# A change to a kernel

A Trainium2 kernel in Tile. Each change is traced through the code before it is run; then its result is given, and at the end why.

## The inputs

From the reference program:

~~~python
D_MODEL = 1024
BATCH = 1
SEQ = 256
DEPTH = 2
DEC_BATCH = 1
DEC_SEQ = 1024
PAST_LEN = 512
GRID_W = 64
HEAD_DIM = 64
N_Q_HEADS = 8
N_KV_HEADS = 2
Q_PER_KV = N_Q_HEADS // N_KV_HEADS
ATTN_W = N_Q_HEADS * HEAD_DIM
KV_W = N_KV_HEADS * HEAD_DIM
Q_BLOCK = 128
ROPE_THETA = 10000.0
ATTN_SCALE = HEAD_DIM ** -0.5
HY_W = 512
HY_SHORT = 3
HY_BANDS = 16
HY_EMB = 2 * HY_BANDS + 1
HY_FH = 64
HY_DECAY_MIN = math.log(100.0) / 1.5
HY_DECAY_MAX = math.log(100.0) / 0.3
LRU_W = 512
LRU_BLOCKS = 8
LRU_BS = LRU_W // LRU_BLOCKS
LRU_CONV = 4
LRU_C = 8.0
D_MIX = ATTN_W + HY_W + LRU_W
PROJ_SIZES = (ATTN_W, KV_W, KV_W, ATTN_W, HY_W, HY_W, HY_W, HY_W, LRU_W, LRU_W)
D_PROJ = sum(PROJ_SIZES)
PROJ_SPLITS = tuple(int(s) for s in np.cumsum(PROJ_SIZES)[:-1])
EPS = 1e-6
F32 = jnp.float32
kernel_name = 'hymba_flow_hybrid_step'
~~~

The reference program's inputs, by name, type and shape:

~~~text
x_prompt: float32 [1, 256, 1024]
x_sample: float32 [1, 1024, 1024]
cache_k: float32 [1, 2, 512, 2, 64]
cache_v: float32 [1, 2, 512, 2, 64]
state_lru: float32 [1, 2, 2, 512]
c: float32 [1, 1024]
c_ctx: float32 [1024]
norm_g: float32 [2, 1024]
w_ada: float32 [2, 1024, 3072]
b_ada: float32 [2, 3072]
w_in: float32 [2, 1024, 4352]
q_norm_g: float32 [2, 64]
k_norm_g: float32 [2, 64]
hy_short_w: float32 [2, 3, 1536]
hy_short_b: float32 [2, 1536]
hy_filt_w1: float32 [2, 33, 64]
hy_filt_b1: float32 [2, 64]
hy_filt_w2: float32 [2, 64, 64]
hy_filt_b2: float32 [2, 64]
hy_filt_w3: float32 [2, 64, 1024]
hy_filt_freq: float32 [2, 2, 64]
hy_filt_decay: float32 [2, 1024]
hy_bias: float32 [2, 512]
lru_conv_w: float32 [2, 4, 512]
lru_conv_b: float32 [2, 512]
lru_wa: float32 [2, 2, 8, 64, 64]
lru_ba: float32 [2, 2, 512]
lru_wx: float32 [2, 2, 8, 64, 64]
lru_bx: float32 [2, 2, 512]
lru_lambda: float32 [2, 2, 512]
w_out: float32 [2, 1536, 1024]
final_g: float32 [1024]
~~~

## The kernel

This version passes the check below. Parts that the changes do not touch are left out, as marked.

~~~python
import math
from contextlib import ExitStack
import numpy as np
import concourse.bass as bass
import concourse.tile as tile
from concourse import mybir
from concourse._compat import with_exitstack
F32 = mybir.dt.float32
F16 = mybir.dt.float16
AF = mybir.ActivationFunctionType
ALU = mybir.AluOpType
AX = mybir.AxisListType
ADD, SUB, MUL, MAX, MIN = ALU.add, ALU.subtract, ALU.mult, ALU.max, ALU.min
P = 128
DEPTH = 2
D = 1024
NL = 1024
NP = 256
T = NL + NP
PAST = 512
NK = PAST + NL + NP
GAP = 1026
W5 = 1288
CH = ((0, 512), (512, 512), (1024, 256))
KT = 8
NMIX = 12
SW = 256.0
SH = 16.0
ISU = 1.0 / (SW * SH)
EPS = 1e-6
MAGIC = 12582912.0
MSC = 16.0
PSH = 8.0 * 12.0 * math.log(2.0)
TWO_PI_HI = 6.28125
TWO_PI_LO = 2.0 * math.pi - 6.28125
# ... lines 36 to 38 left out
TILES = (["k", "v"] + [f"q{h}{g}" for g in range(2) for h in "ab"] + [f"ga{i}" for i in range(4)]
         + [f"hy{n}{i}" for n in "0123" for i in range(4)] + [f"lx{i}" for i in range(4)]
         + [f"gl{i}" for i in range(4)])
TIDX = {n: i for i, n in enumerate(TILES)}
PRM = {}
SPLIT = (("AG", "GV", "AG", "AV", "GG", "AG"), ("VG", "AV", "VG", "VV", "AG", "VV"))
WENG = {"l": "G", "h": "G", "k": "G", "v": "G", "q": "G", "g": "G", "o": "G"}
BUFS = {"h": 8, "f": 4, "a": 8, "y": 8, "by": 6, "ld": 4, "bn": 4, "ba": 2, "wr": 2, "wh": 6, "acc": 2, "s": 2, "o": 2, "m": 2}
R_FS, R_FS1, R_H0, R_H1, R_FM, N_G = 2.0, 3.0, 2.0, 3.0, 1.2, (4, 2)
R_L, R_L3 = 2.2, 1.6
LAST = 2
CE = "V"
XE, SE = "GVVV", "GVG"
QE, BE = "V", "VVVVGGGGGG"
HLO = ((1, 3), (1, 2, 3))
def _prm(name, n):
    PRM[name] = (sum(v[1] for v in PRM.values()), n)
# ... lines 56 to 58 left out
NPRM = sum(v[1] for v in PRM.values())
@with_exitstack
def hybrid_step(ctx, tc, xT, cT, w_ada, w_in, w_out, prm, fpk, w1, w2, w3, decay, ck, cv, wlru,
# ... lines 62 to 64 left out
    cp = ctx.enter_context(tc.tile_pool(name="cp", bufs=1))
    sp = ctx.enter_context(tc.tile_pool(name="sp", bufs=1))
    wp = ctx.enter_context(tc.tile_pool(name="wp", bufs=2))
    sm = ctx.enter_context(tc.tile_pool(name="sm", bufs=2))
    ps = ctx.enter_context(tc.tile_pool(name="ps", bufs=2, space=bass.MemoryType.PSUM))
    dr = ctx.enter_context(tc.tile_pool(name="dr", bufs=1, space=bass.MemoryType.DRAM))
    V, A, G, PE = nc.vector, nc.scalar, nc.gpsimd, nc.tensor
    uid = [0]
    ENG = {"V": V, "G": G}
    def nm(s):
        uid[0] += 1
        return f"{s}_{uid[0]}"
    def S(tag, shape=(P, W5), dt=F32):
        return sp.tile(list(shape), dt, tag=tag, name=nm(tag), bufs=BUFS[tag])
    def Y():
        return S("y", (P, 4, 256))
    def B(tag, shape=(P, 512), dt=F32):
        return S(tag, shape, dt)
    def PS(tag, shape=(P, 512)):
        return ps.tile(list(shape), F32, tag=tag, name=nm(tag), bufs=BUFS[tag])
    def load(dst, src):
        return nc.sync.dma_start(dst, src)
    def stt(out, a, s, b, o0=MUL, o1=ADD, eng=None):
        (eng or V).scalar_tensor_tensor(out, a, s, b, o0, o1)
    def tt(out, a, b, op, eng=None):
        (eng or V).tensor_tensor(out, a, b, op)
    def act(out, a, f, scale=1.0, bias=0.0):
        A.activation(out, a, f, bias=bias, scale=scale)
    def weave(main, *sides):
        have = [0.0] * len(sides)
        for _ in main:
            for i, (g, rate) in enumerate(sides):
                have[i] += rate
                while have[i] >= 1.0:
                    have[i] -= 1.0
                    next(g, None)
    def drain(*gens):
        for g in gens:
            for _ in g:
                pass
    def chain(*gens):
        for g in gens:
            yield from g
    def const(name, shape, src, dt=F32):
        t = cp.tile(list(shape), dt, name=name)
        load(t, src)
        return t
    eps_t = cp.tile([P, 1], F32, name="eps_t")
    V.memset(eps_t, EPS)
    lr_sp = cp.tile([P, DEPTH, 2, 8], F32, name="lr_sp")
    ninv = cp.tile([P, DEPTH, 2, 4], F32, name="ninv")
    Hd = dr.tile([DEPTH, P, 2560], F16, name="Hd")
    modv = cp.tile([P, DEPTH, 24, 2], F32, name="modv")
    sh_t = cp.tile([P, DEPTH, 8, 2], F32, name="sh_t")
    sc_t = cp.tile([P, DEPTH, 8, 2], F32, name="sc_t")
    gt_t = cp.tile([P, DEPTH, 8, 2], F32, name="gt_t")
    fin_t = cp.tile([P, 8], F32, name="fin_t")
    hba = cp.tile([P, DEPTH, 16], F32, name="hba")
    Hl = dr.tile([DEPTH, 2, 8, P, 2, 256], F32, name="Hl")
    Hp = dr.tile([DEPTH, 2, 2, P, 2, 256], F32, name="Hp")
    Xs = dr.tile([KT, P, T], F32, name="Xs")
    Qd = dr.tile([2, 2, 2, P, T], F16, name="Qd")
    Md = dr.tile([8, P, 2, T], F16, name="Md")
    k1 = [cp.tile([P, NK], F16, name=f"k1{g}") for g in range(2)]
    k2 = [cp.tile([P, NK], F16, name=f"k2{g}") for g in range(2)]
    va = [cp.tile([P, NK // P, 2, 65], F16, name=f"va{g}") for g in range(2)]
# ... lines 131 to 134 left out
    def pv(l, name, i=0):
        o, n = PRM[name]
        return pr[:, l, o + i:o + i + 1]
    def pvs(l, name):
        o, n = PRM[name]
        return pr[:, l, o:o + n]
    def small_params():
        V.tensor_scalar(fin_t, pvs(0, "final"), -0.5, None, MUL)
        for l in range(DEPTH):
            o = PRM["qga"][0]
            V.tensor_scalar(pr[:, l, o:o + 3], pr[:, l, o:o + 3], -0.5, None, MUL)
            V.tensor_scalar(hba[:, l, :], pr[:, l, PRM["ba"][0]:PRM["ba"][0] + 16], 0.5, None, MUL)
            e = sm.tile([P, 8], F32, name=nm("e"), tag="e0")
            y = sm.tile([P, 8], F32, name=nm("y"), tag="e1")
            y2 = sm.tile([P, 8], F32, name=nm("y2"), tag="e2")
            z = sm.tile([P, 8], F32, name=nm("z"), tag="e3")
            lam = pvs(l, "lam")
            act(e, lam, AF.Abs)
            act(e, e, AF.Exp, scale=-1.0)
            V.tensor_scalar(y, e, 2.0, None, ADD)
            V.reciprocal(y, y)
            tt(y, y, e, MUL)
            tt(y2, y, y, MUL)
            V.memset(z, 1.0 / 23.0)
            for n in range(21, 0, -2):
                tt(z, z, y2, MUL)
                V.tensor_scalar(z, z, 1.0 / n, None, ADD)
            tt(z, z, y, MUL)
            V.tensor_scalar(y, lam, -1.0, 0.0, MUL, MAX)
            stt(z, z, 2.0, y)
            V.tensor_scalar(lr_sp[:, l, 0], z, -4.0, None, MUL)
            V.tensor_scalar(lr_sp[:, l, 1], z, 4.0, None, MUL)
    def hidden_load():
        w12 = B("ld", (P, 2, P))
        w1_t, w2_t = w12[:33, 0], w12[:, 1]
        load(w1_t, w1)
        load(w2_t, w2)
        ft = [S("a") for _ in range(3)]
        for i, t in enumerate(ft):
            n = min(1024, 2560 - 1024 * i)
            load(t[:33, :n], feats[:, 1024 * i:1024 * i + n])
        return w1_t, w2_t, ft
    def filter_hidden(keep, w1_t, w2_t, ft):
        fbias = sm.tile([P, 8], F32, name="fbias", tag="e0")[:, 0:2]
        tt(fbias, fp[:, 0:2], fp[:, 2:4], MUL)
        ts = [S("h") for _ in range(5)]
        rhs = [ft[c // 2][:33, 512 * (c % 2):512 * (c % 2) + 512] for c in range(5)]
        for st, wt in ((0, w1_t), (1, w2_t)):
            for c, t in enumerate(ts):
                y, k = t[:, :512], t[:, 512:1024]
                p = PS("m")
                PE.matmul(p, wt, rhs[c], start=True, stop=True)
                act(y, p, AF.Identity, scale=fp[:, 2 + st:3 + st], bias=fbias[:, st:st + 1])
                G.tensor_scalar(k, y, 1.0 / (2.0 * math.pi), MAGIC, MUL, ADD)
                G.tensor_scalar(k, k, 1.0, -MAGIC, MUL, ADD)
            for c, t in enumerate(ts):
                y, k = t[:, :512], t[:, 512:1024]
                stt(y, k, -TWO_PI_HI, y)
                stt(y, k, -TWO_PI_LO, y)
                ENG[CE].tensor_scalar(y, y, 3.1415925, -3.1415925, MIN, MAX)
                act(k, y, AF.Sin)
                rhs[c] = k
        for c, t in enumerate(ts):
            hs = B("by" if c < 2 else "ld", (P, 2, 512), F16)
            act(hs[:, 0], rhs[c], AF.Copy, scale=SH)
            stt(hs[:, 1], rhs[c], SH, hs[:, 0], MUL, SUB)
            keep.append(hs)
    def keep_hidden(keep):
        for c, hs in enumerate(keep):
            for l in range(DEPTH):
                load(Hd[l, :, 512 * c:512 * c + 512].rearrange("(x r) c -> r x c", x=2), hs[64 * l:64 * l + 64])
    def butterfly16(u, v, gs):
# ... lines 207 to 231 left out
        s = Y()
        tt(s[:, 0:2], u0[:, 0:2], u1[:, 0:2], ADD, ENG[BE[0]])
        tt(s[:, 2:4], u0[:, 2:4], u1[:, 2:4], ADD, ENG[BE[1]])
        yield
        tt(u0[:, 0:2], u0[:, 0:2], u1[:, 0:2], SUB, ENG[BE[2]])
        tt(u0[:, 2:4], u0[:, 2:4], u1[:, 2:4], SUB, ENG[BE[3]])
        yield
        d, t = u0, u1
        tt(t[:, 0:2], s[:, 0:2], s[:, 2:4], ADD, ENG[BE[4]])
        tt(s[:, 2:4], s[:, 0:2], s[:, 2:4], SUB, ENG[BE[5]])
        yield
        tt(s[:, 0], t[:, 0], t[:, 1], ADD, ENG[BE[6]])
        tt(s[:, 1], t[:, 0], t[:, 1], SUB, ENG[BE[7]])
        gs.update({0: (s[:, 0], s[:, 1]), 4: (s[:, 2], s[:, 3])})
        tt(t[:, 2], d[:, 1], d[:, 3], SUB, ENG[BE[8]])
        tt(t[:, 3], d[:, 1], d[:, 3], ADD, ENG[BE[9]])
        yield
        stt(d[:, 1], t[:, 2], C45, d[:, 0])
# ... lines 250 to 253 left out
    def pairs16(u, v):
        gs, n = {}, 0
        bf = butterfly16(u, v, gs)
        for q in (1, 7, 3, 5, 0, 4, 2, 6):
            while q not in gs or (n < 6 and q in (7, 3, 5)):
                if next(bf, 0) == 0:
                    break
                n += 1
                yield None
                if q in gs:
                    break
            yield q, gs[q]
    def spectrum(g, q, src):
        cn = B("ld", (P, 4, P))
        n = 4 if q == 0 else 3
        load(cn[:, :n], src[q, :, :n])
        m = (0, 1, 2, 3) if q == 0 else (0, 1, 1, 2)
        x = PS("m", (P, 2, 256))
        for o in range(2):
            PE.matmul(x[:, o], cn[:, m[2 * o]], g[0], start=True, stop=False)
            PE.matmul(x[:, o], cn[:, m[2 * o + 1]], g[1], start=False, stop=True)
        return x
    def filter_spectra(l):
        rows = slice(64 * l, 64 * l + 64)
        for hf in range(2):
            wr = B("by", (P, 2, 256))
            for x in range(2):
                load(wr[64 * x:64 * x + 64],
                     w3[rows].rearrange("p (w c) -> p w c", w=2)[:, :, 256 * hf:256 * hf + 256])
            w3_t = B("by", (P, 2, 2, 256), F16)
            act(w3_t[:, 0], wr, AF.Copy, scale=SW)
            stt(w3_t[:, 1], wr, SW, w3_t[:, 0], MUL, SUB)
            dec = B("by", (P, 2, 256))
            load(dec, bass.AP(tensor=decay.tensor, offset=decay.offset + l * 1024 + 256 * hf,
                              ap=[[0, P], [512, 2], [1, 256]]))
            for kind in (1, 0):
                nb = (16, 4)[kind]
                base = (0, 2048)[kind]
                F = [Y() for _ in range(nb // 4)]
                for b4 in range(nb // 4):
                    E = Y()
                    hd = B("ld", (P, 512), F16)
                    load(hd, Hd[l, :, base + 512 * b4:base + 512 * b4 + 512])
                    for j4 in range(4):
                        j = 4 * b4 + j4
                        bw = int(j >= nb // 2)
                        if j4 % 2 == 0:
                            p = PS("m", (P, 2, 256))
                        for x in range(2):
                            PE.matmul(p[:, j4 % 2], hd[:, P * j4:P * j4 + P], w3_t[:, x, bw],
                                      start=(x == 0), stop=(x == 1))
                        act(E[:, j4], dec[:, bw], AF.Exp, scale=ngt[:, 16 * kind + j:16 * kind + j + 1])
                        if j4 % 2 == 1:
                            tt(F[b4][:, j4 - 1:j4 + 1], p, E[:, j4 - 1:j4 + 1], MUL)
                            yield
                    if b4 == nb // 8 and nb == 16:
                        V.memset(F[b4][0:1, 0], 0.0)
                    if nb == 4:
# ... lines 312 to 318 left out
                tt(ac[:, 0], ac[:, 0], ac[:, 1], ADD)
                p = PS("m", (P, 2, 256))
                for i in range(2):
                    PE.matmul(p[:, 0, 2 * i:2 * i + 2], ac[:, 0, P * i:P * i + P], ones[:, :2], start=True, stop=True)
# ... lines 323 to 344 left out
                for step in gs:
# ... lines 346 to 350 left out
                    h = B("by", (P, 2, 256))
                    act(h, x, AF.Copy)
                    load((Hl, Hp)[kind][l, hf, q], h)
                    yield
    def ada(l):
        sc = cp.tile([P, KT, 2], F32, name=f"silu_c{l}") if l == 0 else ada.sc
        if l == 0:
            ada.sc = sc
            th = sm.tile([P, KT, 2], F32, name="th_c")
            act(th, cT_t, AF.Tanh, scale=0.5)
            V.tensor_scalar(th, th, 0.5, 0.5, MUL, ADD)
            tt(sc, th, cT_t, MUL)
        W = 1024 if l == 0 else 512
        for c in range(3072 // W):
            if l == 0:
                p = [PS("s"), PS("s")]
            else:
                p = [PS("acc")]
            for k in range(KT):
                wt = Y().rearrange("p a b -> p (a b)") if l == 0 else B("bn")
                load(wt[:, :W], w_ada[l, k, :, W * c:W * c + W])
                for i, pi in enumerate(p):
                    PE.matmul(pi[:2], sc[:, k], wt[:, 512 * i:512 * i + 512], start=(k == 0), stop=(k == KT - 1))
            for i, pi in enumerate(p):
                row = B("ba" if l == 0 else "bn")
                V.tensor_copy(row[:2, :512], pi[:2])
                pt = PS("o" if l == 0 else "acc")
                for j in range(4):
                    PE.transpose(pt[:, 2 * j:2 * j + 2], row[:2, P * j:P * j + P], ident[:2, :2])
                o = W // P * c + 4 * i
                b = pr[:, l, PRM["b_ada"][0] + o:PRM["b_ada"][0] + o + 4]
                tt(modv[:, l, o:o + 4], pt[:, :8].rearrange("p (a b) -> p a b", b=2),
                   b[:, :, None].to_broadcast([P, 4, 2]), ADD)
            if (c + 1) * W == 2048:
                ada_in(l)
            yield
        V.tensor_scalar(gt_t[:, l], modv[:, l, 16:24], 1.0 / SW, None, MUL)
    def ada_in(l):
        V.tensor_scalar(sh_t[:, l], modv[:, l, 0:8], SH, None, MUL)
        g = pvs(l, "norm_g")
        V.tensor_scalar(sc_t[:, l], modv[:, l, 8:16], 1.0, -0.5 * SH, ADD, MUL)
        tt(sc_t[:, l], sc_t[:, l], g[:, :, None].to_broadcast([P, 8, 2]), MUL)
    def rstd_m2(out, ss, n):
        t = rstd_ln(ss, n)
        act(t, t, AF.Exp, scale=-0.5)
        rstd_newton(out, ss, n, t)
    def rstd_ln(ss, n):
        t = B("bn")[:, :ss.shape[-1]]
        act(t, ss, AF.Ln, scale=1.0 / n, bias=eps_t)
        return t
    def rstd_newton(out, ss, n, t):
        y = B("bn")[:, :ss.shape[-1]]
        V.tensor_scalar(y, ss, 1.0 / n, EPS, MUL, ADD)
        tt(y, y, t, MUL)
        tt(y, y, t, MUL)
        stt(out, y, -3.0, t, ADD, MUL)
    class Squares:
        def __init__(self):
            self.acc = {c0: B("by") for c0, n in CH}
        def at(self, c0, n):
            return self.acc[c0][:, :n]
        def add(self, i, x, c0, n, eng):
            d = self.at(c0, n)
            if i == 0:
                act(d, x, AF.Square)
            else:
                sq = B("bn")[:, :n]
                act(sq, x, AF.Square)
                tt(d, d, sq, ADD, eng)
        def rstd_all(self, chunks):
            p, t = {}, {}
            for c0, n in chunks:
                p[c0] = PS("m")[:, :n]
                PE.matmul(p[c0], ones, self.at(c0, n), start=True, stop=True)
            for c0, n in chunks:
                t[c0] = rstd_ln(p[c0], D)
            for c0, n in chunks:
                act(t[c0], t[c0], AF.Exp, scale=-0.5)
            for c0, n in chunks:
                rstd_newton(self.at(c0, n), p[c0], D, t[c0])
                yield c0, n, self.at(c0, n)
        def rstd(self, c0, n):
            p = PS("m")
            PE.matmul(p[:, :n], ones, self.at(c0, n), start=True, stop=True)
            r = B("bn")
            rstd_m2(r[:, :n], p[:, :n], D)
            return r[:, :n]
    def make_h(l, h, xs, c0, n):
        s = 0 if c0 < NL else 1
        for i in range(KT):
            x = xs[i][:, c0:c0 + n]
            hi, lo = h[i][:, 0, c0:c0 + n], h[i][:, 1, c0:c0 + n]
            if l == 0:
                act(hi, x, AF.Identity, scale=sc_t[:, l, i, s:s + 1], bias=sh_t[:, l, i, s:s + 1])
                V.tensor_scalar(x, x, sc_t[:, l, i, s:s + 1], sh_t[:, l, i, s:s + 1], MUL, ADD)
            else:
                act(hi, x, AF.Copy)
            tt(lo, x, hi, SUB, V if i % 4 in HLO[l] else G)
    def h_tiles():
        return [S("h", (P, 2, W5), F16) for _ in range(KT)]
    def split_w(src, eng):
        raw = wp.tile([P, 512], F32, tag="wr", name=nm("wr"), bufs=BUFS["wr"])
        load(raw, src)
        hi = wp.tile([P, 512], F16, tag="wh", name=nm("wh"), bufs=BUFS["wh"])
        lo = wp.tile([P, 512], F16, tag="wl", name=nm("wl"), bufs=BUFS["wh"])
        if eng == "V":
            act(hi, raw, AF.Copy, scale=SW)
            stt(lo, raw, SW, hi, MUL, SUB)
        else:
            G.tensor_scalar(raw, raw, SW, 0.0, MUL, ADD)
            act(hi, raw, AF.Copy)
            tt(lo, raw, hi, SUB, G)
        return hi, lo
    class Weights:
        def __init__(self):
            self.todo, self.done, self.live = [], {}, []
            for l in range(DEPTH):
                hy = lambda i: [f"hy{n}{i}" for n in (2, 1, 0, 3)]
                names = [f"l{x}{i}" for i in range(4) for x in ("x", "g")]
                names = [n.replace("lg", "gl") for n in names]
                names += hy(0) + hy(1) + ["k", "v", "qa0", "qb0"] + hy(2) + hy(3) + ["qa1", "qb1"]
                names += [f"ga{i}" for i in range(4)] + list(range(KT))
                self.todo += [(l, n) for n in names]
            self.cap = BUFS["wh"]
        def pull(self, need=None):
            while self.todo:
                l, n = self.todo[0]
                size = 3 if isinstance(n, int) else 2
                if need not in self.done and need is not None:
                    pass
                elif sum(x[1] for x in self.live) + size > self.cap:
                    break
                self.todo.pop(0)
                self.live.append(((l, n), size))
                if isinstance(n, int):
                    v = [split_w(w_out[l, n, :, 512 * i:512 * i + 512], WENG["o"]) for i in (1, 2, 0)]
                else:
                    v = [split_w(w_in[l, TIDX[n], :, 512 * i:512 * i + 512], WENG[n[0]]) for i in range(2)]
                self.done[l, n] = v
        def get(self, l, n):
            self.pull((l, n))
            return self.done[l, n]
        def free(self, l, n):
            self.live = [x for x in self.live if x[0] != (l, n)]
            self.pull()
    W = Weights()
    def proj(w, h, c0, n):
        acc = PS("acc")
        for k in range(KT):
            for j, (wi, x) in enumerate(((0, 0), (0, 1), (1, 0))):
                PE.matmul(acc[:, :n], w[k // 4][wi][:, P * (k % 4):P * (k % 4) + P], h[k][:, x, c0:c0 + n],
                          start=(k == 0 and j == 0), stop=(k == KT - 1 and j == 2))
        return acc[:, :n]
    def inproj_steps(l, name, h, evac):
        w = W.get(l, name)
        for c0, n in CH:
            a = proj(w, h, c0, n)
            if c0 == NL:
                W.free(l, name)
            evac(c0, n, a)
            yield
    def raw_chunk(t, acc, n):
        act(t[:, :n], acc, AF.Copy, scale=ISU)
        return t[:, :n]
    def plain(dst):
        return lambda c0, n, a: act(dst[:, c0:c0 + n], a, AF.Copy, scale=ISU)
    def padded(dst):
        G.memset(dst[:, 0:1], 0.0)
        G.memset(dst[:, 1025:1027], 0.0)
        G.memset(dst[:, 1283:1285], 0.0)
        return lambda c0, n, a: act(dst[:, c0 + 1 + 2 * (c0 >= NL):c0 + 1 + 2 * (c0 >= NL) + n], a, AF.Copy, scale=ISU)
    def gated(dst):
        def f(c0, n, a):
            d = dst[:, c0:c0 + n]
            act(d, a, AF.Tanh, scale=0.5 * ISU)
            stt(d, d, 1.0, a, ADD, MUL)
        return f
    GS = 0.5 * ISU
    def conv(u, taps, bias):
        t = S("a")
        for a, b, o in ((0, NL, 0), (NL, T, GAP - NL)):
            act(t[:, a:b], u[:, a + o:b + o], AF.Identity, scale=taps[0], bias=bias)
            for j in range(1, len(taps)):
                stt(t[:, a:b], u[:, a + o + j:b + o + j], taps[j], t[:, a:b])
        return t
    def mix_split(m):
        mx = S("a", (P, 2, W5), F16)
        act(mx[:, 0, :T], m[:, :T], AF.Copy)
        tt(mx[:, 1, :T], m[:, :T], mx[:, 0, :T], SUB, G)
        return mx
    def park(i, m):
        for c0, n in CH:
            t = B("ba", (P, 2, 512), F16)
            act(t[:, 0, :n], m[:, c0:c0 + n], AF.Copy)
            tt(t[:, 1, :n], m[:, c0:c0 + n], t[:, 0, :n], SUB, G)
            load(Md[i, :, :, c0:c0 + n], t[:, :, :n])
    def lru_in(l, i, h, out):
        u, gate = S("f"), S("f")
        out.append((u, gate))
        wu, wg = W.get(l, f"lx{i}"), W.get(l, f"gl{i}")
        eu, eg = padded(u), gated(gate)
        for c0, n in CH:
            a = proj(wu, h, c0, n)
            if c0 == NL:
                W.free(l, f"lx{i}")
            eu(c0, n, a)
            yield
            a = proj(wg, h, c0, n)
            if c0 == NL:
                W.free(l, f"gl{i}")
            eg(c0, n, a)
            yield
    def lru_post(l, i, out):
        u, gate = out[i]
        xc = conv(u, [pv(l, "lw", 4 * i + j) for j in range(4)], pv(l, "lb", i))
        wt = B("ld", (P, 4, P))
        load(wt, wlru[l, i])
        yield
        st = []
        for d in range(2):
            ta, ti = S("a"), S("a")
            for c0, n in CH:
                for z, dst, bo_ in ((0, ta, 4 * d + i), (1, ti, 8 + 4 * d + i)):
                    p = PS("s")
                    PE.matmul(p[:, :n], wt[:, 2 * d + z], xc[:, c0:c0 + n], start=True, stop=True)
                    act(dst[:, c0:c0 + n], p[:, :n], AF.Tanh, scale=0.5, bias=hba[:, l, bo_:bo_ + 1])
                yield
            s_, n_ = lr_sp[:, l, 0, 4 * d + i:4 * d + i + 1], lr_sp[:, l, 1, 4 * d + i:4 * d + i + 1]
            a = S("a")
            act(a[:, :T], ta[:, :T], AF.Exp, scale=s_, bias=s_)
            act(ta[:, :T], ta[:, :T], AF.Tanh, scale=n_, bias=n_)
            a2 = S("a")
            tt(a2[:, :T], a[:, :T], a[:, :T], MUL, G)
            stt(ti[:, :T], ti[:, :T], 1.0, xc[:, :T], ADD, MUL)
            stt(ta[:, :T], a2[:, :T], 1.0, ta[:, :T], ADD, MUL)
            st.append((a, ta, ti))
            yield
        for d, (a, ta, ti) in enumerate(st):
            act(ta[:, :T], ta[:, :T], AF.Sqrt, scale=0.25)
        ys = []
        for d, (a, ta, ti) in enumerate(st):
            tt(ti[:, :T], ti[:, :T], ta[:, :T], MUL)
            h0 = pv(l, "h0", 4 * d + i)
            L, Q = slice(0, NL), slice(NL, T)
            if d:
                L, Q = slice(NL - 1, None, -1), slice(T - 1, NL - 1, -1)
# ... lines 597 to 599 left out
            load(newh[l, d, i], ta[:, e:e + 1])
            ys.append(ta)
            yield
        m = ys[0]
# ... lines 604 to 608 left out
    def hyena_in(l, hf, h, out):
        zs, xg = [], []
        for i in (2 * hf, 2 * hf + 1):
# ... lines 612 to 621 left out
            stt(cs[0][:, :T], cs[0][:, :T], GS, gate[:, :T], MUL, MUL)
            zs.append(cs[1])
            xg.append(cs[0])
        out.append((zs, xg))
    def hyena_post(l, hf, out):
        zs, xg = out[hf]
        zt = [Y() for _ in range(3)]
        for j in range(10):
            if j % 2 == 0:
                p = PS("m", (P, 2, 256))
            for i in range(2):
                PE.transpose(p[:, j % 2, P * i:P * i + P], zs[i][:, P * j:P * j + P], ident)
            if j % 2:
                act(zt[j // 4][:, j % 4 - 1:j % 4 + 1], p, AF.Copy)
                yield
        ys = [S("a") for _ in range(2)]
        pos = {0: 0, 4: 1, 2: 2, 6: 3, 1: 4, 7: 5, 3: 6, 5: 7}
        for kind in (1, 0):
# ... lines 640 to 652 left out
            for step in gs:
# ... lines 654 to 672 left out
                if q == 0:
                    V.tensor_copy(y[0:1], pr1[0:1])
                vp = PS("m", (P, 2, 256))
                for i in range(2):
                    for o in range(2):
                        PE.matmul(vp[:, i], y[:, o, P * i:P * i + P], iv[:, o], start=(o == 0), stop=(o == 1))
                act(vv[pos_k[q] // 2][:, pos_k[q] % 2], vp, AF.Copy)
                yield
            def C(q):
                return vv[pos_k[q] // 2][:, pos_k[q] % 2, :, 0:P]
            def Sn(q):
                return vv[pos_k[q] // 2][:, pos_k[q] % 2, :, P:2 * P]
            def CS(q):
                return vv[pos_k[q] // 2][:, pos_k[q] % 2]
# ... lines 687 to 752 left out
        for i in range(2):
            yield
            ch = 2 * hf + i
            y = ys[i]
            act(y[:, :NL], y[:, :NL], AF.Copy, scale=ninv[:, l, 0, ch:ch + 1])
            act(y[:, NL:T], y[:, NL:T], AF.Copy, scale=ninv[:, l, 1, ch:ch + 1])
            tt(y[:, :T], y[:, :T], xg[i][:, :T], MUL)
            yield
            park(ch, y)
    def ropes(c0, n):
        t = [B("ba") for _ in range(2)]
        for i in range(2):
            load(t[i][:, :n], rope[:, i, c0:c0 + n])
        return t[0][:, :n], t[1][:, :n]
    def head_rstd(srcs, kind, n):
        p = PS("s")
        for i, t in enumerate(srcs):
            sq = B("bn")
            act(sq[:, :n], t, AF.Square)
            PE.matmul(p[:, :n], bo[:, kind], sq[:, :n], start=(i == 0), stop=(i == len(srcs) - 1))
        r = B("bn")
        rstd_m2(r[:, :n], p[:, :n], 64)
        return r[:, :n]
    def kv(l, h):
        wk, wv = W.get(l, "k"), W.get(l, "v")
        def place(kk, c0, n):
            for g in range(2):
                for o in range(2):
                    src = slice(64 * o + 32 * g, 64 * o + 32 * g + 32)
                    load(k1[g][32 * o:32 * o + 32, c0:c0 + n], kk[src, 0, :n])
                    load(k1[g][64 + 32 * o:96 + 32 * o, c0:c0 + n], kk[src, 1, :n])
                    load(k2[g][32 * o:32 * o + 32, c0:c0 + n], kk[src, 0, :n])
        ckt = B("ba")
        load(ckt, ck[l])
        kc = S("f", (P, 2, PAST), F16)
        act(kc[:, 0], ckt, AF.Copy)
        tt(kc[:, 1], ckt, kc[:, 0], SUB, G)
        place(kc, 0, PAST)
        for g in range(2):
            cvt = B("ba", (P, 4, 64))
            load(cvt, cv[l, :, :, g])
            act(va[g][:, 0:4, 0, 0:64], cvt, AF.Copy)
            tt(va[g][:, 0:4, 1, 0:64], cvt, va[g][:, 0:4, 0, 0:64], SUB, G)
        for c0, n in CH:
            raw = S("f", (P, 2, 512))
            kk = S("f", (P, 2, 512), F16)
            x = proj(wk, h, c0, n)
            if c0 == NL:
# ... lines 801 to 805 left out
            if c0 < NL:
                sw = B("bn")
                load(sw[0:64, :n], x[64:128])
                load(sw[64:128, :n], x[0:64])
                cos, sin = ropes(c0, n)
                tt(x, x, cos, MUL)
                stt(sw[:, :n], sw[:, :n], sg, sin, MUL, MUL)
                tt(x, x, sw[:, :n], ADD)
            else:
                load(newk[l], x)
            act(kk[:, 0, :n], x, AF.Copy)
            tt(kk[:, 1, :n], x, kk[:, 0, :n], SUB, G)
            place(kk, PAST + c0, n)
# ... lines 819 to 823 left out
            if c0 >= NL:
                load(newv[l], v)
            p = PS("o", (P, 4, 2, 64))
            m = n // P
            for j in range(m):
                PE.transpose(p[:, j], v[:, P * j:P * j + P], ident)
            s0 = (PAST + c0) // P
            for g in range(2):
                dst = va[g][:, s0:s0 + m]
                act(dst[:, :, 0, 0:64], p[:, :m, g], AF.Copy)
                tt(dst[:, :, 1, 0:64], p[:, :m, g], dst[:, :, 0, 0:64], SUB)
    def queries(l, g, h):
        wa, wb = W.get(l, f"qa{g}"), W.get(l, f"qb{g}")
        for c0, n in CH:
            raw, pq = S("f", (P, 2, 512)), S("f", (P, 2, 2, 512), F16)
            a = proj(wa, h, c0, n)
            if c0 == NL:
# ... lines 841 to 851 left out
            if c0 < NL:
                cos, sin = ropes(c0, n)
                t0, t1 = B("bn")[:, :n], B("bn")[:, :n]
                tt(t0, b, sin, MUL)
                tt(t1, a, sin, MUL, ENG[QE])
                tt(a, a, cos, MUL)
                tt(b, b, cos, MUL)
                tt(a, a, t0, SUB)
                tt(b, b, t1, ADD)
            for o, q in enumerate((a, b)):
                d = pq[:, o]
                act(d[:, 0, :n], q, AF.Copy)
                tt(d[:, 1, :n], q, d[:, 0, :n], SUB, G)
                for x in range(2):
                    load(Qd[g, o, x, :, c0:c0 + n], d[:, x, :n])
    def q_load(pair):
        g = pair // 2
        q1, q2 = S("a", (P, 2, W5), F16), S("a", (P, 2, W5), F16)
        for e in range(2):
            r = 32 * ((2 * pair + e) % 4)
# ... lines 872 to 876 left out
        mxl = sm.tile([P, 16, 3], F32, tag="mxl", name=nm("mxl"))
        m = sm.tile([P, 20], F32, tag="mm", name=nm("mm"))
        return g, q1, q2, mxl, m
    def q_max(st, i):
# ... lines 881 to 883 left out
        if qt < 8:
            for c in range(3):
                p = PS("m")
                PE.matmul(p, lhs, k1[g][:, 512 * c:512 * c + 512], start=True, stop=True)
                V.tensor_reduce(mxl[:, 8 * e + qt, c:c + 1], p, AX.X, MAX)
        else:
            p = PS("m")
            PE.matmul(p[:, :NP], lhs, k1[g][:, PAST + NL:NK], start=True, stop=True)
            o = 16 + 2 * e + qt - 8
            V.tensor_reduce(m[:, o:o + 1], p[:, :NP], AX.X, MAX)
    def q_finish(st):
        g, q1, q2, mxl, m = st
        V.tensor_reduce(m[:, 0:16], mxl, AX.X, MAX)
        p = PS("o")
        PE.transpose(p[:20, :P], m, ident)
        mt = sm.tile([20, P], F16, tag="mt", name=nm("mt"))
        V.tensor_scalar(mt, p[:20, :P], -1.0 / MSC, PSH / MSC, MUL, ADD)
        for e in range(2):
            load(q2[64:65, e, 0:NL], mt[8 * e:8 * e + 8])
            load(q2[64:65, e, NL:T], mt[16 + 2 * e:18 + 2 * e])
    def scores(st, e, c0, last):
# ... lines 905 to 908 left out
        for s2 in range(0, ns, 2):
            p = PS("acc" if s2 % 4 else "s", (P, 2, 256))
            for j in range(2):
                kc = slice(P * (s0 + s2 + j), P * (s0 + s2 + j) + P)
                PE.matmul(p[:, j], k1[g][:, kc], q1[:, e, qs], start=True, stop=False)
                PE.matmul(p[:, j], k2[g][:65, kc], q2[:65, e, qs], start=False, stop=True)
            if s2 % 4 == 0:
                pt = S("y", (P, 2, 4, 256), F16)
                pts.append(pt)
            x = B("by", (P, 2, 256))
            k = s2 % 4
            hi = pt[:, 0, k:k + 2]
            act(x, p, AF.Exp, scale=0.125)
            how = SPLIT[last][s2 // 2]
            if how[0] == "A":
                act(hi, p, AF.Exp, scale=0.125)
            elif how[0] == "V":
                V.tensor_copy(hi, x)
# ... lines 927 to 930 left out
    def values(st, e, c0, pts, ob):
        g = st[0]
        s0, ns = (0, 12) if c0 < NL else (12, 2)
        o = PS("o", (P, 2, 2, 65))
        for qt in range(2):
            for s in range(ns):
# ... lines 937 to 939 left out
        ri = sm.tile([P, 2, 1], F32, tag="ri", name=nm("ri"))
# ... lines 941 to 945 left out
    def emit_out(ob, gate, c0):
        p = PS("o")
        for qt in range(2):
            PE.transpose(p[:, P * qt:P * qt + P], ob[:, qt].rearrange("p a b -> p (a b)"), ident)
        g = gate[:, c0:c0 + 256]
        stt(g, p[:, :256], GS, g, MUL, MUL)
    def first_max(st):
        st[0] = q_load(0)
        for i in range(20):
            q_max(st[0], i)
            yield
        q_finish(st[0])
        yield
    def gate_steps(l, h, gates, which):
        for i in which:
            gates[i] = S("f")
            yield from inproj_steps(l, f"ga{i}", h, gated(gates[i]))
    def attention(l, h, st, gates, fill, every):
        units = [(p, c0, e) for p in range(4) for c0 in range(0, T, 256) for e in range(2)]
        prev, mix = None, []
        for n, (pair, c0, e) in enumerate(units):
            k = n % 10
            if n % every == 0:
                next(fill, None)
            if pair < 3:
                if k == 0:
                    st[pair + 1] = q_load(pair + 1)
                for i in range(2 * k, 2 * k + 2):
                    q_max(st[pair + 1], i)
                if k == 9:
                    q_finish(st[pair + 1])
            pts = scores(st[pair], e, c0, pair == 3)
            if e == 0:
                ob = B("ba", (P, 2, 2, 64))
            if prev is not None:
                values(*prev[0])
                if prev[0][1]:
                    emit_out(prev[0][4], gates[prev[1]], prev[0][2])
                    if prev[0][2] == T - 256:
                        mix.append(mix_split(gates[prev[1]]))
            prev = ((st[pair], e, c0, pts, ob), pair)
        drain(fill)
        values(*prev[0])
        emit_out(prev[0][4], gates[3], prev[0][2])
        mix.append(mix_split(gates[3]))
        return mix
    def outproj(l, mix, xn, sq, rs):
        for ds in [(d,) for d in range(KT - LAST)] + [tuple(range(KT - LAST, KT))]:
            xo = {d: S("f" if d < 4 else "a") for d in ds}
            xn += xo.values()
            for c0, n in CH:
                for d in ds:
                    w = W.get(l, d)
                    xi = B("bn")
                    load(xi[:, :n], (xT if l == 0 else Xs)[d, :, c0:c0 + n])
                    acc = PS("acc")
                    for ki in range(NMIX):
                        k = (ki + 4) % NMIX
                        hi, lo = w[ki // 4]
                        cs = slice(P * (k % 4), P * (k % 4) + P)
                        for j, (wt, x) in enumerate(((hi, 0), (hi, 1), (lo, 0))):
                            PE.matmul(acc[:, :n], wt[:, cs], mix[k][:, x, c0:c0 + n],
                                      start=(ki == 0 and j == 0), stop=(ki == NMIX - 1 and j == 2))
                    if c0 == NL:
                        W.free(l, d)
                    s = 0 if c0 < NL else 1
                    x = xo[d][:, c0:c0 + n]
                    stt(x, acc[:, :n], gt_t[:, l, d, s:s + 1], xi[:, :n])
                    sq.add(d, x, c0, n, V)
                    if l == 0 and len(ds) > 1:
                        load(Xs[d, :, c0:c0 + n], x)
                    elif l == 0 and c0 == NL:
                        load(Xs[d], xo[d][:, :T])
                    yield
                if ds[-1] == KT - 1:
                    rs[c0] = sq.rstd(c0, n)
                    if l + 1 == DEPTH or c0 == 0:
                        through(l, c0, n, xn, rs[c0])
    def through(l, c0, n, xs, r):
        s = 0 if c0 < NL else 1
        for i in range(KT):
            x = xs[i][:, c0:c0 + n]
            if l + 1 < DEPTH:
                stt(x, x, sc_t[:, l + 1, i, s:s + 1], r, MUL, MUL)
                act(x, x, AF.Identity, bias=sh_t[:, l + 1, i, s:s + 1])
            else:
                stt(x, x, fin_t[:, i:i + 1], r, MUL, MUL)
                load(yT[i, :, c0:c0 + n], x)
    fp = const("fp", [P, 4], fpk)
    hid, hin = [], hidden_load()
    xs = [S("f" if i < 4 else "a") for i in range(KT)]
    def x_load(c0, n):
        for i in range(KT):
            load(xs[i][:, c0:c0 + n], xT[i, :, c0:c0 + n])
    def x_norm(chunks):
        for c0, n in chunks:
            for i in range(KT):
                sq.add(i, xs[i][:, c0:c0 + n], c0, n, ENG[SE[c0 // 512]])
        for c0, n, r in sq.rstd_all(chunks):
            for i in range(KT):
                x = xs[i][:, c0:c0 + n]
                tt(x, x, r, MUL, ENG[XE[i % 4]])
    x_load(*CH[0])
    ones = const("ones", [P, P], ones_h)
    cT_t = const("cT", [P, KT, 2], cT)
    pr = const("pr", [P, DEPTH, NPRM], prm)
    ident = const("ident", [P, P], ident_in)
    sq, rs = Squares(), {}
    ada0 = ada(0)
    next(ada0)
    x_norm(CH[:1])
    filter_hidden(hid, *hin)
    next(ada0)
    for c in CH[1:]:
        x_load(*c)
    W.pull()
    h = h_tiles()
    make_h(0, h, xs, *CH[0])
    x_norm(CH[1:])
    for c in CH[1:]:
        make_h(0, h, xs, *c)
    keep_hidden(hid)
    bo = const("bo", [P, 2, P], bones)
    ngt = const("ngt", [P, 20], negt)
    sg = const("sg", [P, 1], sgn)
    small_params()
    for l in range(DEPTH):
        if l:
            h = h_tiles()
            for c0, n in CH:
                if c0:
                    through(l - 1, c0, n, xs, rs[c0])
                make_h(l, h, xs, c0, n)
        out = []
        fs = filter_spectra(0) if l == 0 else iter(())
        weave(lru_in(l, 0, h, out), (fs, R_FS))
        if l == 0:
            drain(ada0)
        for i in range(1, 4):
            weave(lru_in(l, i, h, out), (lru_post(l, i - 1, out), R_L), (fs, R_FS))
        post = lru_post(l, 3, out)
        hout = []
        weave(hyena_in(l, 0, h, hout), (post, R_L3), (fs, R_FS))
        drain(post, fs)
        post = hyena_post(l, 0, hout)
        weave(chain(kv(l, h), queries(l, 0, h), hyena_in(l, 1, h, hout)), (post, R_H0))
        drain(post)
        st, gates = {}, [None] * 4
        post, fm = hyena_post(l, 1, hout), first_max(st)
        weave(chain(queries(l, 1, h), gate_steps(l, h, gates, range(N_G[l]))), (post, R_H1), (fm, R_FM))
        drain(fm, post)
        fill = chain(ada(1) if l == 0 else iter(()), gate_steps(l, h, gates, range(N_G[l], 4)))
        mix = attention(l, h, st, gates, fill, 4 if l == 0 else 3)
        for i in range(8):
            m = S("h", (P, 2, W5), F16)
            load(m[:, :, :T], Md[i])
            mix.append(m)
        xs, sq, rs = [], Squares(), {}
        fs = filter_spectra(1) if l == 0 else iter(())
        weave(outproj(l, mix, xs, sq, rs), (fs, R_FS1))
        drain(fs)
def _dft(Q):
    N, hq = 128 * Q, Q // 2
    p, r, r6 = np.arange(128.0)[:, None], np.arange(128.0)[None, :], np.arange(64.0)[None, :]
    fw, iv = np.zeros((hq, 128, 4, 128)), np.zeros((hq, 128, 2, 256))
    a0, a8 = 2 * np.pi * p * (Q * r6) / N, 2 * np.pi * p * (hq + Q * r6) / N
    alt = np.cos(np.pi * np.arange(128))
    fw[0, :, 0, :64], fw[0, :, 1, 64:] = np.cos(a0), np.cos(a8)
    fw[0, :, 2, :64], fw[0, :, 3, 64:] = -np.sin(a0), -np.sin(a8)
# ... lines 1115 to 1125 left out
def _feats(L):
    f32 = np.float32
    t = np.linspace(0.0, 1.0, L, dtype=f32)
    w = (f32(2.0 * math.pi) * np.arange(L, dtype=f32)) / f32(L)
    f = np.linspace(1e-4, 15, 16, dtype=f32)
    ang = (f[None, :] * w[:, None]).astype(f32).astype(np.float64)
    ft = np.concatenate([t[:, None], np.cos(ang), -np.sin(ang)], 1).astype(f32)
    idx = np.concatenate([np.arange(L), [0], np.arange(L - 1, 0, -1)])
    return ft[idx].T, t[idx]
def _layout(I):
    f32 = np.float32
    a = {k: np.asarray(v) for k, v in I.items()}
    o = {}
    o["xT"] = np.concatenate([a["x_sample"][0], a["x_prompt"][0]], 0).T.reshape(8, 128, T)
    o["cT"] = np.stack([a["c"][0], a["c_ctx"]], -1).reshape(8, 128, 2).transpose(1, 0, 2)
    o["w_ada"] = a["w_ada"].reshape(DEPTH, 8, 128, 3072)
# ... lines 1142 to 1156 left out
    o["w_out"] = w.transpose(0, 3, 2, 1, 4).reshape(DEPTH, 8, 128, NMIX * 128)
    pk = np.zeros((128, DEPTH, NPRM), f32)
    def put(l, name, v):
        s, n = PRM[name]
        pk[:, l, s:s + n] = v
    col = lambda v, n: v.reshape(n, 128).T
    for l in range(DEPTH):
        put(l, "norm_g", col(a["norm_g"][l], 8))
        put(l, "b_ada", col(a["b_ada"][l], 24))
        put(l, "qga", np.tile(a["q_norm_g"][l][0::2], 4)[:, None])
        put(l, "qgb", np.tile(a["q_norm_g"][l][1::2], 4)[:, None])
# ... lines 1168 to 1173 left out
        put(l, "lb", col(a["lru_conv_b"][l], 4))
        put(l, "ba", col(a["lru_ba"][l], 8))
        put(l, "bx", col(a["lru_bx"][l], 8))
        put(l, "lam", col(a["lru_lambda"][l], 8))
        put(l, "h0", col(a["state_lru"][0, l], 8))
        put(l, "final", col(a["final_g"], 8))
    o["prm"] = pk
    o["fpk"] = np.stack([a["hy_filt_b1"].reshape(128), a["hy_filt_b2"].reshape(128),
                         a["hy_filt_freq"][:, 0].reshape(128), a["hy_filt_freq"][:, 1].reshape(128)], 1)
# ... lines 1183 to 1203 left out
    o["feats"] = np.concatenate([fl, fp_], 1)
    o["negt"] = -np.concatenate([tl, tp]).reshape(20, 128).T
    inv = f32(10000.0) ** (-np.arange(16, dtype=f32) / f32(16))
    tok = np.arange(NL)
    ang = np.concatenate([(tok // 64).astype(f32)[None] * inv[:, None], (tok % 64).astype(f32)[None] * inv[:, None]], 0)
    cs = np.stack([np.cos(ang.astype(np.float64)), np.sin(ang.astype(np.float64))], 1).astype(f32)
    o["rope"] = np.tile(cs, (4, 1, 1))
    o["sgn"] = np.repeat([-1.0, 1.0], 64)[:, None].astype(f32)
    o["ones_h"] = np.ones((128, 128), f32)
    g0 = np.arange(128) // 32
    o["bones"] = np.stack([(g0[:, None] == g0[None]), ((g0 % 2)[:, None] == (g0 % 2)[None])], 1).astype(f32)
    o["ident_in"] = np.eye(128, dtype=f32)
    o["fwl"], o["ivl"] = _dft(16)
    o["fwp"], o["ivp"] = _dft(4)
    return o
_ARGS = ["xT", "cT", "w_ada", "w_in", "w_out", "prm", "fpk", "w1", "w2", "w3", "decay", "ck", "cv", "wlru",
         "feats", "negt", "rope", "sgn", "ones_h", "hbias", "bones", "ident_in", "fwl", "fwp", "ivl", "ivp"]
_OUTS = [("yT", (8, 128, T)), ("newk", (DEPTH, 128, NP)), ("newv", (DEPTH, 128, NP)), ("newh", (DEPTH, 2, 4, 128, 1))]
def kernel(**inputs):
# ... lines 1223 to 1227 left out
    for name in _ARGS:
        v = np.ascontiguousarray(lay[name])
        arrays[f"in_{name}"] = v
        args.append(nc.dram_tensor(f"in_{name}", v.shape, mybir.dt.from_np(v.dtype), kind="ExternalInput").ap())
    for name, shape in _OUTS:
        args.append(nc.dram_tensor(f"out_{name}", shape, F32, kind="ExternalOutput").ap())
# ... lines 1234 to 1243 left out
~~~

## The check

Each version is built for the chip and then run in the instruction-level simulator with its race detector on. The run must end, and the outputs must be finite and agree with the reference within bounds. A version can fail by a data race, a semaphore race, a deadlock, NaN or inf, wrong values, a read of memory that it has not written, or a refusal by the build. The simulator fills memory that was never written with NaN and refuses most reads of bytes that still belong to an earlier tile. Tile gives a tile its slot at its first write; tiles of one tag take their slots in the order in which the code first writes them, while other ready work may be reordered; a deadlock over slots is found when the kernel is built. The race detector takes semaphore waits and drains, with what follows from them, as order. Queue order serves between TensorE's matmuls and transposes, except in the row-tile case below; on another engine it does not order a compute instruction's write after an earlier compute instruction's read, whatever the distance. It also counts as data races, when nothing orders them, two engines on one PSUM bank and 32-partition quadrant, reads included; two matmuls from different row tiles of one tiling mode into one bank and quadrant; and two Pool instructions in which different Q7 cores both read or both write the same 16 partitions, the cores being counted from each operand's start partition. A wait on an engine's compute instruction covers its earlier compute instructions. Most reads of SBUF or PSUM bytes last written under another tensor's name are refused, padding included.

## Change 1, to the kernel above

~~~diff
--- before.py
+++ after.py
@@ -419,8 +419,8 @@
                 tt(d, d, sq, ADD, eng)
         def rstd_all(self, chunks):
             p, t = {}, {}
-            for c0, n in chunks:
-                p[c0] = PS("m")[:, :n]
+            for tag, (c0, n) in zip(("m", "m", "acc"), chunks):
+                p[c0] = PS(tag)[:, :n]
                 PE.matmul(p[c0], ones, self.at(c0, n), start=True, stop=True)
             for c0, n in chunks:
                 t[c0] = rstd_ln(p[c0], D)
@@ -435,6 +435,8 @@
             r = B("bn")
             rstd_m2(r[:, :n], p[:, :n], D)
             return r[:, :n]
+    def h_tiles():
+        return [S("h", (P, 2, W5), F16) for _ in range(KT)]
     def make_h(l, h, xs, c0, n):
         s = 0 if c0 < NL else 1
         for i in range(KT):
@@ -446,8 +448,6 @@
             else:
                 act(hi, x, AF.Copy)
             tt(lo, x, hi, SUB, V if i % 4 in HLO[l] else G)
-    def h_tiles():
-        return [S("h", (P, 2, W5), F16) for _ in range(KT)]
     def split_w(src, eng):
         raw = wp.tile([P, 512], F32, tag="wr", name=nm("wr"), bufs=BUFS["wr"])
         load(raw, src)
@@ -544,12 +544,14 @@
             act(t[:, 0, :n], m[:, c0:c0 + n], AF.Copy)
             tt(t[:, 1, :n], m[:, c0:c0 + n], t[:, 0, :n], SUB, G)
             load(Md[i, :, :, c0:c0 + n], t[:, :, :n])
-    def lru_in(l, i, h, out):
+    def lru_in(l, i, h, out, prep=None):
         u, gate = S("f"), S("f")
         out.append((u, gate))
         wu, wg = W.get(l, f"lx{i}"), W.get(l, f"gl{i}")
         eu, eg = padded(u), gated(gate)
         for c0, n in CH:
+            if prep:
+                prep(c0, n)
             a = proj(wu, h, c0, n)
             if c0 == NL:
                 W.free(l, f"lx{i}")
@@ -996,7 +998,7 @@
             for c0, n in CH:
                 for d in ds:
                     w = W.get(l, d)
-                    xi = B("bn")
+                    xi = B("ba")
                     load(xi[:, :n], (xT if l == 0 else Xs)[d, :, c0:c0 + n])
                     acc = PS("acc")
                     for ki in range(NMIX):
@@ -1019,8 +1021,11 @@
                     yield
                 if ds[-1] == KT - 1:
                     rs[c0] = sq.rstd(c0, n)
-                    if l + 1 == DEPTH or c0 == 0:
-                        through(l, c0, n, xn, rs[c0])
+                    if c0 == CH[1][0]:
+                        through(l, *CH[0], xn, rs[0])
+        if l + 1 == DEPTH:
+            for c0, n in CH[1:]:
+                through(l, c0, n, xn, rs[c0])
     def through(l, c0, n, xs, r):
         s = 0 if c0 < NL else 1
         for i in range(KT):
@@ -1029,56 +1034,51 @@
                 stt(x, x, sc_t[:, l + 1, i, s:s + 1], r, MUL, MUL)
                 act(x, x, AF.Identity, bias=sh_t[:, l + 1, i, s:s + 1])
             else:
-                stt(x, x, fin_t[:, i:i + 1], r, MUL, MUL)
+                if c0 == NL and i % 3 == 1:
+                    act(x, x, AF.Copy, scale=fin_t[:, i:i + 1])
+                    tt(x, x, r, MUL, G)
+                else:
+                    stt(x, x, fin_t[:, i:i + 1], r, MUL, MUL)
                 load(yT[i, :, c0:c0 + n], x)
     fp = const("fp", [P, 4], fpk)
     hid, hin = [], hidden_load()
-    xs = [S("f" if i < 4 else "a") for i in range(KT)]
-    def x_load(c0, n):
-        for i in range(KT):
-            load(xs[i][:, c0:c0 + n], xT[i, :, c0:c0 + n])
-    def x_norm(chunks):
-        for c0, n in chunks:
-            for i in range(KT):
-                sq.add(i, xs[i][:, c0:c0 + n], c0, n, ENG[SE[c0 // 512]])
-        for c0, n, r in sq.rstd_all(chunks):
-            for i in range(KT):
-                x = xs[i][:, c0:c0 + n]
-                tt(x, x, r, MUL, ENG[XE[i % 4]])
-    x_load(*CH[0])
+    xs = []
+    for i in range(KT):
+        t = S("f" if i < 4 else "a")
+        load(t[:, :T], xT[i])
+        xs.append(t)
+    ident = const("ident", [P, P], ident_in)
     ones = const("ones", [P, P], ones_h)
+    bo = const("bo", [P, 2, P], bones)
+    pr = const("pr", [P, DEPTH, NPRM], prm)
+    ngt = const("ngt", [P, 20], negt)
     cT_t = const("cT", [P, KT, 2], cT)
-    pr = const("pr", [P, DEPTH, NPRM], prm)
-    ident = const("ident", [P, P], ident_in)
+    sg = const("sg", [P, 1], sgn)
     sq, rs = Squares(), {}
+    for i in range(KT):
+        for c0, n in CH:
+            sq.add(i, xs[i][:, c0:c0 + n], c0, n, ENG[SE[c0 // 512]])
+    filter_hidden(hid, *hin)
     ada0 = ada(0)
     next(ada0)
-    x_norm(CH[:1])
-    filter_hidden(hid, *hin)
+    for c0, n, r in sq.rstd_all(CH):
+        for i in range(KT):
+            x = xs[i][:, c0:c0 + n]
+            tt(x, x, r, MUL, ENG[XE[i % 4]])
     next(ada0)
-    for c in CH[1:]:
-        x_load(*c)
     W.pull()
-    h = h_tiles()
-    make_h(0, h, xs, *CH[0])
-    x_norm(CH[1:])
-    for c in CH[1:]:
-        make_h(0, h, xs, *c)
-    keep_hidden(hid)
-    bo = const("bo", [P, 2, P], bones)
-    ngt = const("ngt", [P, 20], negt)
-    sg = const("sg", [P, 1], sgn)
-    small_params()
     for l in range(DEPTH):
-        if l:
-            h = h_tiles()
-            for c0, n in CH:
-                if c0:
-                    through(l - 1, c0, n, xs, rs[c0])
-                make_h(l, h, xs, c0, n)
+        h = h_tiles()
+        def prep(c0, n):
+            if l and c0:
+                through(l - 1, c0, n, xs, rs[c0])
+            make_h(l, h, xs, c0, n)
+            if l == 0 and c0 == NL:
+                keep_hidden(hid)
+                small_params()
         out = []
         fs = filter_spectra(0) if l == 0 else iter(())
-        weave(lru_in(l, 0, h, out), (fs, R_FS))
+        weave(lru_in(l, 0, h, out, prep), (fs, R_FS))
         if l == 0:
             drain(ada0)
         for i in range(1, 4):
~~~

### Trace

1. The hunks, in the diff's order.
 - `rstd_all`: PSUM tags become "m", "m", "acc" for its chunks.
 - `h_tiles` moves above `make_h`; body unchanged.
 - `lru_in`: new `prep` called per chunk before `proj`.
 - `outproj`: `xi` moves from tag "bn" (4 slots) to "ba" (2 slots); `through` for chunk 0 is called after chunk 512's rstd; for the last layer the other chunks run after the loops.
 - `through`: final layer, c0 = 1024, i in 1, 4, 7 uses ScalarE plus GpSimd.
 - Prologue: whole-row loads of x, constants reordered, squares over all chunks first, `filter_hidden` before the first `next(ada0)`, `rstd_all(CH)` after it, `make_h`, `keep_hidden` and `small_params` through `prep`.

2. `rstd_all(CH)` on PSUM. Tags: m 2, s 2, o 2, acc 2, eight banks. Three chunks take m, m, acc; all three are held until `rstd_newton` reads them. Does any of them wait for a fourth? No: two m and one acc fit. In `p[c0] = PS(tag)[:, :n]` the tile `PS(tag)` is full shape (128, 512), legal. The `bn` tag: three `rstd_ln` tiles t live, then each `rstd_newton` takes a y, one more: 4 of 4 slots. The second y waits for t[0] or the first y to be released, both last read in the first newton. Tiles are first written in code order: t0, t1, t2, y0, y1, y2; y1 reuses t0's slot after its last read. It closes.

3. `Squares.acc`: three "by" tiles of 6 slots, live until the norm. `filter_hidden` takes `B("by" if c < 2 else "ld")`: 2 by, 3 ld. by: 3 + 2 = 5 of 6. In ld (4 slots): w12, then three hs = 4. keep_hidden releases hs. What else takes "ld" or "by" before keep_hidden? Now keep_hidden runs in `prep` for c0 = 1024, inside `lru_in(l,0)` woven with `fs` at rate 2.0. This is the place to run by hand.

4. The weave: `for _ in main` advances main to its first yield, then sides. Main trip 1: prep(0,512), proj u, yield. Then fs advances twice. fs's code: hf 0: `wr = B("by", ...)`, `w3_t = B("by")`, `dec = B("by")`, then kind 1, `F = [Y() ...]` 4, `E = Y()`, `hd = B("ld", (P, 512), F16)`, and `load(hd, Hd[l, :, base + 512 * b4:...])`. Hd is written only by `keep_hidden(hid)`. Does that load come before keep_hidden? fs is stepped after main's first yield (chunk 0, before c0 == NL). The order of main: prep(0), yield, yield, prep(512), yield, yield, prep(1024) with keep_hidden. So fs has been advanced 4 times after chunk 0 and 4 more after chunk 512: 8 steps before keep_hidden is traced.

5. Is the rate and l as assumed? `R_FS` = 2.0, from `R_FS, R_FS1, ... = 2.0, 3.0`. `weave(lru_in(l, 0, h, out, prep), (fs, R_FS))` with l = 0 gives `fs = filter_spectra(0)`. After main's first yield, have = 2.0, so `next(g)` runs twice. The first `next` runs from the start of the generator to its first `yield`, under `if j4 % 2 == 1` at j4 = 1. That stretch holds `load(hd, Hd[0, :, 0:512])`. base for kind 1 is 2048 from `(0, 2048)[kind]`: kind 1 gives base 2048 and nb = `(16, 4)[1]` = 4. So the load is `Hd[0, :, 2048:2560]`, one b4. Hence the first read is of Hd columns 2048 to 2559, in DRAM, traced before any write to Hd.

6. Is Hd written anywhere else? `Hd = dr.tile([DEPTH, P, 2560], F16)`; printed lines show only `load(Hd[l, :, 512 * c:512 * c + 512]..., hs[...])` in `keep_hidden`. Left-out lines in filter_spectra could not plausibly write the hidden layer. So at tracing the read precedes the write: Tile sees no earlier write to depend on, and the later keep_hidden write becomes a write after read. The tile is unwritten when read, hence the simulator meets memory never written, filled with NaN.

7. Could the read fall after the write by scheduling? Tile tracks dependencies in traced order, so the write waits for the earlier read. No schedule brings the data first.

8. ngt is read in the same stretch (`scale=ngt[:, 16 * kind + j:...]`); it is now loaded in the prologue, so that part closes. `pr`-derived values from `small_params` (hba, lr_sp) are first used in `lru_post`, later than prep(1024). `fin_t` is used only at the end. `gt_t` is written when ada finishes; `sc_t`, `sh_t` come from `ada_in` at (c+1)*W == 2048, that is W = 1024, c = 1, the second `next(ada0)`, which precedes prep. These close.

9. What of the slots before keep_hidden? hs of c = 0, 1 hold two by, hs of c = 2..4 hold three ld. fs takes by: wr, w3_t, dec make 2 + 3 = 5 with Squares.acc released after `rstd_all`. Then `h = B("by", (P, 2, 256))` would follow. ld: 3 held, hd takes the fourth; later, `spectrum` takes `cn = B("ld", (P, 4, P))`, which can take that slot once it is free again. With eight steps before keep_hidden, kind 1 takes 2 yields for b4 = 0, then spectra steps. Those all fit through one ld slot as far as the printed lines show, so no certain slot cycle appears; filter_spectra is partly left out.

10. Could a slot cycle nevertheless be met at build, before the read? The h tag: `ts` take 5 of 8 for filter_hidden; `h_tiles` takes 8 new. These `ts` are last read by the hs splits in `filter_hidden`, so `h_tiles` proceeds without keep_hidden. Tag a: ft 3, x 4, 7 of 8. Tag f: x 4, of 4; `lru_in` takes `u, gate = S("f"), S("f")`.

11. That last point needs its own run. u and gate are first written after proj of chunk 0, by `padded(u)` memsets, traced before the loop over chunks, and so before prep(0). xs[0..3] hold all four f slots and are still read by make_h for chunks 512 and 1024, traced later. u's first write waits for an f slot; xs[0] is released after prep(1024), which reads it at `act(hi, x, ...)`. Does prep(1024) depend on u? None of its instructions reads or writes u; `make_h` depends on xs, sc_t, sh_t and h. But engines: u's memsets run on GpSimd, ahead in trace order; a scheduler may run other ready work past them, so make_h at 1024 can go first. However, the acc of chunk 0 must be evacuated into u: acc has 2 slots, and the acc tiles of later chunks are not needed by make_h. No slot cycle follows from these: xs → make_h → release → u → evacuations.

12. hs slots and fs in that wait: ld and by chains do not depend on u. So the build is not shown to stop on slots. W.pull at free uses wr, wh, and u does not wait for it.

13. Remaining places. `xi` in "ba": 2 slots, written by a load and read by one stt per step; only overlap shrinks. `through` for c0 = 1024: `act(x, x, AF.Copy, scale=fin_t[:, i:i + 1])`, then `tt(x, x, r, MUL, G)`, all SBUF (r is a "bn" tile), legal for GpSimd. rs[0] and rs[512] are bn tiles, live with rs[1024]: 3 of 4, and each `rstd` needs r, t, y.

14. That count is tight: r = `B("bn")` is first written in `rstd_newton`, after t and y. For chunk 1024 in layer 1, chunk 512's r is still held, chunk 0's released by `through`; t, y, r make 4. In layer 0, rs[512] and `sq.add`'s sq tile precede likewise. This fits.

15. Weighing. The certain fault is the read of `Hd[0, :, 2048:2560]` by the first step of `filter_spectra(0)`, traced two chunks ahead of `keep_hidden`. It is met on every schedule, since the write is ordered behind the read. The bytes were never written, so a refusal of the unwritten read is the forecast; NaN spreading from them, or a build stop on slots, is the lesser chance.

Verdict before the run: it reads memory that it has not written, or goes out of bounds (chance of passing: 4 in 100).

### Result

The version produced NaN or inf.

~~~text
NonfiniteError: Hd_76 has 65536 nan elements, 100%
~~~

## Trying a fix

Steps 5, 6 and 15 found this fault: `Hd_76` is `Hd`, and 65536 is 128 × 512, the size of one `hd` load, all of it unwritten. A repair must trace `keep_hidden` before the first step of `fs`; `prep` for chunk 0 does so and stays in place.

~~~diff
--- before.py
+++ after.py
@@ -1074,5 +1074,5 @@
                 through(l - 1, c0, n, xs, rs[c0])
             make_h(l, h, xs, c0, n)
-            if l == 0 and c0 == NL:
+            if l == 0 and c0 == 0:
                 keep_hidden(hid)
                 small_params()
~~~

`prep(0, 512)` runs before the first yield of `lru_in`, so every load from `Hd` now follows its writes in the trace. The stores need only the five `hs` tiles, which frees two "by" and three "ld" slots earlier. `small_params` moves along and needs only `pr` and small tiles. The remaining risk is a later fault hidden by the NaN; the slot counts close, so a pass is likely. Chance of passing: 89 in 100.

The patched version passed the check.

The run confirms that tracing `keep_hidden` in the first `prep` removes the NaN, and that the slots close; the patched version was not run on a chip. The patch cures the fault and gives up nothing that the change set out to do, beyond the later place of the two calls in `prep`. `small_params` moved along without need. No other hunk was tested alone, and the printed lines show no other place to mend.

## Why change 1 failed

Dependencies follow traced order, so a write traced after a read can only wait for it; the order comes from the code, and the fill of unwritten memory with NaN is the checker's rule. Before the change, `keep_hidden(hid)` stood ahead of the layer loop, and so ahead of every advance of `fs`.

A chip would be harmed too (not run): the filter would be built from whatever those HBM bytes held, NaN or not.

The trace in hindsight. The forecast of an unwritten read is right and the reported NaN confirms it, but step 15 ranked the form of failure wrongly. Step 7 holds and decides that no schedule could help.

False statements in the steps:
- Step 4, "`F = [Y() ...]` 4": kind 1 has `nb` 4, so `nb // 4` gives 1.
- Step 5, "That stretch holds `load(hd, Hd[0, :, 0:512])`": with `base` 2048 the columns are 2048 to 2559, as the same step goes on to say.
- Step 11, "u and gate are first written after proj of chunk 0": `padded(u)` memsets `u` before any `proj`.
- Step 13, "live with rs[1024]: 3 of 4": `through` has read `rs[0]` by then, so two, as step 14 counts.
- Step 15, "a refusal of the unwritten read": the run reported NaN.

Step 6 guessed about left-out lines. The failing version was built and reached the simulator, and a deadlock over slots is found at the build, which settles the slot doubts of steps 9 to 14.

To carry over. When a producer call moves into a callback of a generator that is woven with its consumer, count the yields: the write must be traced before the `next` in which the consumer first reads the data (here its first), since Tile orders by traced order.
